# A change to a kernel

A Trainium2 kernel in Tile for eight cores. Each change is traced through the code before it is run; then its result is given, and at the end why.

## The inputs

From the reference program:

~~~python
D_MODEL = 1024
BATCH = 1
SEQ = 1024
DEPTH = 1
GRID_W = 64
CTX_LEN = 256
HEAD_DIM = 64
DIFF_HEADS = 4
DIFF_V_DIM = 2 * HEAD_DIM
GQA_HEADS = 8
GQA_KV_HEADS = 2
MIX_WIDTH = DIFF_HEADS * DIFF_V_DIM + GQA_HEADS * HEAD_DIM
IN_SIZES = (DIFF_HEADS * 2 * HEAD_DIM, DIFF_HEADS * 2 * HEAD_DIM, DIFF_HEADS * DIFF_V_DIM,
            GQA_HEADS * HEAD_DIM, GQA_KV_HEADS * HEAD_DIM, GQA_KV_HEADS * HEAD_DIM)
IN_WIDTH = sum(IN_SIZES)
ROPE_THETA = 10000.0
Q_BLOCK = 128
N_EXPERTS = 64
N_GROUPS = 8
TOPK_GROUPS = 4
TOP_K = 8
EXPERT_DIM = 256
SHARED_DIM = 256
ROUTED_SCALE = 2.5
EXPERT_BLOCK = 256
N_MOD = 6
EPS = 1e-6
kernel_name = "hybrid_diffattn_gqa_moe_dit_block"
_drawn_inputs = setup_float32
def setup_float32(seed: int = 0) -> dict:
    key = jax.random.key(0)
    ks = jax.random.split(key, 32)
    f32 = jnp.float32
    def nrm(k, shape, scale):
        return jax.random.normal(k, shape, f32) * scale
    def gain(k, shape):
        return 1.0 + 0.1 * jax.random.normal(k, shape, f32)
    L, D = DEPTH, D_MODEL
    return {
        "x": nrm(ks[0], (BATCH, SEQ, D), 1.0),
        "c": nrm(ks[1], (BATCH, D), 1.0),
        "ctx": nrm(ks[2], (BATCH, CTX_LEN, D), 1.0),
        "c_ctx": nrm(ks[3], (D,), 1.0),
        "w_mod": nrm(ks[4], (L, D, N_MOD * D), D ** -0.5),
        "b_mod": nrm(ks[5], (L, N_MOD * D), 0.02),
        "g_pre_mix": gain(ks[6], (L, D)),
        "g_post_mix": gain(ks[7], (L, D)),
        "w_in": nrm(ks[8], (L, D, IN_WIDTH), D ** -0.5),
        "q_norm_g": gain(ks[9], (L, HEAD_DIM)),
        "k_norm_g": gain(ks[10], (L, HEAD_DIM)),
        "lambda_q1": nrm(ks[11], (L, HEAD_DIM), 0.1),
        "lambda_k1": nrm(ks[12], (L, HEAD_DIM), 0.1),
        "lambda_q2": nrm(ks[13], (L, HEAD_DIM), 0.1),
        "lambda_k2": nrm(ks[14], (L, HEAD_DIM), 0.1),
        "subln_g": gain(ks[15], (L, DIFF_V_DIM)),
        "w_out": nrm(ks[16], (L, MIX_WIDTH, D), MIX_WIDTH ** -0.5),
        "g_pre_ffn": gain(ks[17], (L, D)),
        "g_post_ffn": gain(ks[18], (L, D)),
        "w_router": nrm(ks[19], (L, D, N_EXPERTS), D ** -0.5),
        "router_bias": nrm(ks[20], (L, N_EXPERTS), 0.01),
        "w_exp_gate": nrm(ks[21], (L, N_EXPERTS, D, EXPERT_DIM), D ** -0.5),
        "w_exp_up": nrm(ks[22], (L, N_EXPERTS, D, EXPERT_DIM), D ** -0.5),
        "w_exp_down": nrm(ks[23], (L, N_EXPERTS, EXPERT_DIM, D), EXPERT_DIM ** -0.5),
        "w_sh_gate": nrm(ks[24], (L, D, SHARED_DIM), D ** -0.5),
        "w_sh_up": nrm(ks[25], (L, D, SHARED_DIM), D ** -0.5),
        "w_sh_down": nrm(ks[26], (L, SHARED_DIM, D), SHARED_DIM ** -0.5),
    }
def setup_float32(seed=0):
    import zlib
    import numpy as np
    out = dict(_drawn_inputs(seed))
    spreads = {}
    factors = {}
    for name, (base, spread) in spreads.items():
        noise = np.random.default_rng([zlib.crc32(name.encode()), seed]).standard_normal(out[name].shape)
        drawn = base * np.exp(spread * noise) if base else spread * noise
        out[name] = __import__('jax').numpy.asarray(drawn.astype(out[name].dtype))
    for name, factor in factors.items():
        out[name] = (out[name] * factor).astype(out[name].dtype)
    return out
def setup_inputs():
    return {k: jnp.asarray(v).astype(jnp.bfloat16) for k, v in setup_float32(0).items()}
~~~

## The kernel

This version passes the check below. Parts that the changes do not touch are left out, as marked.

~~~python
from contextlib import ExitStack
import numpy as np
import concourse.bass as bass
from concourse import mybir
BF = mybir.dt.bfloat16
FH = mybir.dt.float16
F32 = mybir.dt.float32
I32 = mybir.dt.int32
ACT = mybir.ActivationFunctionType
ALU = mybir.AluOpType
AX = mybir.AxisListType
ET = mybir.EngineType
RG = [list(range(8))]
EPS = 1e-6
NXB = 5
NXM = 8
NXW = 3
PADROWS = 128
BOUND = 480.0
NEARLY = 3
NMID = 6
DEPTH = 3
NP = 10
def input_shard_spec():
    return {}
def _rope_tables():
    tok = np.arange(1024)
    pos = np.stack([tok // 64, tok % 64]).astype(np.float32)
    freq = (10000.0 ** (-np.arange(16, dtype=np.float32) / 16)).astype(np.float32)
    cos = np.zeros((128, 1024), np.float32)
    sin = np.zeros((128, 1024), np.float32)
    rot = np.zeros((128, 128), np.float32)
    for p in range(128):
        d = p % 64
        ang = (pos[d // 32] * freq[d % 16]).astype(np.float32)
        cos[p] = np.cos(ang)
        sin[p] = np.sin(ang)
        if d % 32 < 16:
            rot[p + 16, p] = -1.0
        else:
            rot[p - 16, p] = 1.0
    return cos, sin, rot
def kernel(tc, ins, outs):
    nc = tc.nc
    out = outs[0]
    es = ExitStack()
    with es:
        _body(tc, nc, ins, out, es)
def _body(tc, nc, ins, out, es):
    PE, DVE, SC, GP, SY = nc.tensor, nc.vector, nc.scalar, nc.gpsimd, nc.sync
    pid = nc.partition_id(engines=[ET.SP, ET.Activation, ET.Pool, ET.DVE])
    cos_np, sin_np, rot_np = _rope_tables()
    ident_np = np.eye(128, dtype=np.float32)
    tri_np = np.triu(np.ones((128, 128), np.float32), 1)
    blk_np = np.zeros((128, 128), np.float32)
    blk_np[:64, :64] = 1
    blk_np[64:, 64:] = 1
    ones_np = np.ones((128, 128), np.float32)
    iop_np = np.tile(np.arange(128, dtype=np.float32)[None] + 1, (128, 1))
    c16 = np.concatenate([ident_np, tri_np, ones_np, rot_np, iop_np, cos_np, sin_np], 1).astype(np.float16)
    import ml_dtypes
    cbf = np.concatenate([ident_np, blk_np], 1).astype(ml_dtypes.bfloat16)
    p_ = np.arange(128, dtype=np.float32)[:, None]
    tokid = (np.arange(8, dtype=np.float32)[None] * 128 + p_ + 1)
    c32 = np.concatenate([
        tokid,
        1025.0 + p_,
        np.tile(np.arange(8, dtype=np.float32)[None] * 8, (128, 1)),
        np.ones((128, 64), np.float32),
    ], 1).astype(np.float32)
    c16_d = nc.inline_tensor(c16, name="c16tab")
    cbf_d = nc.inline_tensor(cbf, name="cbftab")
    c32_d = nc.inline_tensor(c32, name="c32tab")
    pid_d = nc.inline_tensor(np.tile(np.arange(8, dtype=np.float32)[:, None], (1, 128)), name="pidtab")
    per = es.enter_context(tc.sbuf_pool(name="per", bufs=1))
    es_a = ExitStack()
    atp = es_a.enter_context(tc.sbuf_pool(name="atp", bufs=1))
    pp = es_a.enter_context(tc.sbuf_pool(name="pp", bufs=NP))
    dr = es.enter_context(tc.tile_pool(name="dr", bufs=1, space=bass.MemoryType.DRAM))
    es_f = ExitStack()
    fr = es_f.enter_context(tc.sbuf_pool(name="front", bufs=1))
    tmp = es_f.enter_context(tc.sbuf_pool(name="ftmp", bufs=3))
    es_x = ExitStack()
    fx = es_x.enter_context(tc.sbuf_pool(name="fx", bufs=1))
    xst = es_x.enter_context(tc.sbuf_pool(name="xst", bufs=5))
    xnp = es_x.enter_context(tc.sbuf_pool(name="xnp", bufs=3))
    x_t = ins["x"].rearrange("o (t p) d -> p (o t) d", p=128)
    ctx_t = ins["ctx"].rearrange("o (t p) d -> p (o t) d", p=128)
    wmod = ins["w_mod"].rearrange("o (p k) n -> p (o k) n", p=128)
    bmod = ins["b_mod"]
    win = ins["w_in"].rearrange("o (k p) n -> p (o k) n", p=128)
    cv = fr.tile([128, 8, 2], BF, name="cv")
    wm1 = fx.tile([128, 8, 256], BF, name="wm1")
    bm1 = fr.tile([128, 2], BF, name="bm1")
    gpre = fr.tile([128, 8], BF, name="gpre")
    c16t = fr.tile([128, 640 + 2048], FH, name="c16t")
    cbft = per.tile([128, 256], BF, name="cbft")
    c32t = per.tile([128, c32.shape[1]], F32, name="c32t")
    qkg = fr.tile([128, 2], BF, name="qkg")
    wraw = fr.tile([128, 8, 448], BF, name="wraw")
    wm2 = fr.tile([128, 8, 512], BF, name="wm2")
    bm2 = fr.tile([128, 512], BF, name="bm2")
    gvec = fr.tile([128, 3, 1024], BF, name="gvec")
    gmx = fr.tile([128, 2, 64], BF, name="gmx")
    xown = atp.tile([128, 1024], BF, name="xown")
    sublc = atp.tile([128, 1], BF, name="sublc")
    rbias = per.tile([128, 64], BF, name="rbias")
    lamv = atp.tile([128, 4, 64], BF, name="lamv")
    wout = atp.tile([128, 8, 1024], BF, name="wout")
    wrt = per.tile([128, 8, 64], BF, name="wrt")
    wshg = per.tile([128, 8, 512], BF, name="wshg")
    wshd = per.tile([128, 2, 1024], BF, name="wshd")
    ident = per.tile([128, 128], FH, name="ident")
    tri = per.tile([128, 128], FH, name="tri")
    ones = per.tile([128, 128], FH, name="ones")
    iop = per.tile([128, 128], FH, name="iop")
    SC.dma_start(out=cv[:, :, 0], in_=ins["c"].rearrange("o (p k) -> p (o k)", p=128))
    xsb = []
    xsrc = [x_t[:, 2 * i:2 * i + 2, :] for i in range(4)] + [ctx_t]
    for i in range(5):
        xsb.append(xst.tile([128, 2, 1024], BF, name="xt"))
    def ldx(i):
        SY.dma_start(out=xsb[i][:], in_=xsrc[i][:, :, :])
    SY.dma_start(out=cv[:, :, 1], in_=ins["c_ctx"].rearrange("(p k) -> p k", p=128))
    SY.dma_start(out=wm1[:], in_=wmod[:, :, bass.ds(pid * 256, 256)])
    SY.dma_start(out=ident[:], in_=c16_d[:, 0:128])
    SY.dma_start(out=c32t[:], in_=c32_d[:, :])
    with nc.allow_non_contiguous_dma(reason="small per-partition vectors"):
        SY.dma_start(out=bm1[:], in_=bmod[:, bass.ds(pid * 256, 256)].rearrange("o (g p) -> p (o g)", p=128))
        SY.dma_start(out=gpre[:], in_=ins["g_pre_mix"].rearrange("o (k p) -> p (o k)", p=128))
    ldx(0)
    ldx(1)
    rot = c16t[:, 384:512]
    cosT = c16t[:, 640:1664]
    sinT = c16t[:, 1664:2688]
    identb = cbft[:, 0:128]
    blk2 = cbft[:, 128:256:64]
    tokid_t = c32t[:, 0:8]
    padrow_t = c32t[:, 8:9]
    g8_t = c32t[:, 9:17]
    one_t = c32t[:, 17:81]
    weg = ins["w_exp_gate"].rearrange("o e (k p) n -> p (o e) k n", p=128)
    weu = ins["w_exp_up"].rearrange("o e (k p) n -> p (o e) k n", p=128)
    wed = ins["w_exp_down"].rearrange("o e (k p) n -> p (o e) k n", p=128)
    hd = dr.tile([1024 + PADROWS, 1024], FH, name="hd")
    acc = dr.tile([1024 + PADROWS, 1024], BF, name="acc")
    zt = per.tile([128, 1024], BF, name="zt")
    GP.memset(zt[:], 0.0)
    ps_es = ExitStack()
    pmm = ps_es.enter_context(tc.psum_pool(name="pmm", bufs=1))
    ssp = pmm.tile([128, 512], F32, name="m0")
    psx_es, psb_es = ExitStack(), ExitStack()
    pmx = psx_es.enter_context(tc.psum_pool(name="pmx", bufs=1))
    psf = psx_es.enter_context(tc.psum_pool(name="psf", bufs=2))
    pbb = psb_es.enter_context(tc.psum_pool(name="pbb", bufs=1, side="right"))
    def bank_of(name):
        return pools[name[0]].tile([128, 512], F32, name=name)
    pools = {"x": pmx, "b": pbb, "m": pmm}
    es_ms = ExitStack()
    es_ms.enter_context(tc.manual_schedule(engines={ET.PE, ET.DVE, ET.Activation, ET.Pool, ET.SP}))
    V = atp.tile([128, 10, 194], FH, name="V")
    GP.memset(V[:, :, 0:1], 1.0)
    GP.memset(V[:, :, 193:194], 1.0)
    sall = fr.tile([128, 5, 4], F32, name="sall")
    DVE.memset(sall[:], 0.0)
    g32 = fr.tile([128, 2], F32, name="g32")
    DVE.memset(g32[0:64, :], 1.0)
    csil = fr.tile([128, 8, 2], FH, name="csil")
    epst = per.tile([128, 4], F32, name="epst")
    DVE.memset(epst[:], EPS)
    mhalf = per.tile([128, 4], F32, name="mhalf")
    GP.memset(mhalf[:], -0.5)
    dum = fr.tile([128, 4], F32, name="dum")
    SC.activation(dum[:, 0:1], epst[:, 0:1], ACT.Silu)
# ... lines 175 to 181 left out
    m1 = fr.tile([128, 2, 2], F32, name="m1")
# ... lines 183 to 185 left out
    ldx(3)
    SY.dma_start(out=wraw[:, :, 128:192], in_=win[:, :, bass.ds(pid * 64 + 512, 64)])
    SY.dma_start(out=wraw[:, :, 192:256], in_=win[:, :, bass.ds((pid // 4) * 64 + 2048, 64)])
    SY.dma_start(out=wraw[:, :, 0:64], in_=win[:, :, bass.ds(pid * 64, 64)])
    SY.dma_start(out=wraw[:, :, 64:128], in_=win[:, :, bass.ds(pid * 64 + 1536, 64)])
    ldx(4)
    with nc.allow_non_contiguous_dma(reason="small per-partition vectors"):
# ... lines 193 to 196 left out
    SY.dma_start(out=cbft[:], in_=cbf_d[:, :])
    SY.dma_start(out=wraw[:, :, 256:384], in_=win[:, :, bass.ds((pid // 2) * 128 + 1024, 128)])
    SY.dma_start(out=wraw[:, :, 384:448], in_=win[:, :, bass.ds((pid // 4) * 64 + 2176, 64)])
    pidf = per.tile([128, 1], F32, name="pidf")
    with nc.allow_non_contiguous_dma(reason="small per-partition vectors"):
        SY.dma_start(out=pidf[:], in_=pid_d[bass.ds(pid, 1), :].rearrange("o p -> p o"))
    SY.dma_start(out=gmx[:, 0, :], in_=ins["q_norm_g"][0, :].partition_broadcast(128))
    SY.dma_start(out=gmx[:, 1, :], in_=ins["k_norm_g"][0, :].partition_broadcast(128))
    SY.dma_start(out=wm2[:], in_=wmod[:, :, bass.ds(pid * 512 + 2048, 512)])
    SY.dma_start(out=bm2[:], in_=bmod[0, bass.ds(pid * 512 + 2048, 512)].partition_broadcast(128))
    for i, n in enumerate(["g_post_mix", "g_pre_ffn", "g_post_ffn"]):
        SY.dma_start(out=gvec[:, i, :], in_=ins[n][0, :].partition_broadcast(128))
    for i, n in enumerate(["lambda_q1", "lambda_k1", "lambda_q2", "lambda_k2"]):
        SY.dma_start(out=lamv[:, i, :], in_=ins[n][0, :].partition_broadcast(128))
    with nc.allow_non_contiguous_dma(reason="small per-partition vectors"):
        SY.dma_start(out=sublc[:], in_=ins["subln_g"].rearrange("o d -> d o"))
    SY.dma_start(out=xown[:], in_=ins["x"][0, bass.ds(pid * 128, 128), :])
    SY.dma_start(out=rbias[:], in_=ins["router_bias"][0, :].partition_broadcast(128))
    SY.dma_start(out=tri[:], in_=c16_d[:, 128:256])
# ... lines 216 to 222 left out
    tc.add_manual_dep(w0.ins, m1i.ins.name, mybir.DependencyInfo(mybir.DependencyClass.Sync, mybir.DependencyReason.DATA),
                      reason="the exchange goes first")
    ev1 = fr.tile([128, 8, 4], F32, name="ev1")
    with tc.collective(replica_groups=RG, shared_outs=[ev1[:]], sems=1) as cc:
        (r,) = cc.sems
        n = cc.remote_dma_broadcast_einops(ev1[:], m1[:].rearrange("p a b -> p (a b)"), remote_sem=r,
                                           repeat="R p f -> S p R f")
        cc.wait_inc(r, n, acquire=[ev1[:]])
    shv = ev1[:, 0:4, :].rearrange("p r (g v) -> p (r g) v", g=2)
    scv = ev1[:, 4:8, :].rearrange("p r (g v) -> p (r g) v", g=2)
    xnT = fr.tile([128, 8, 1280], FH, name="xnT")
    ssx = fr.tile([128, 10], F32, name="ssx")
    rsx = fr.tile([128, 10], F32, name="rsx")
    junk = fx.tile([128, 1024], BF, name="junk")
    junk2 = fx.tile([128, 1024], BF, name="junk2")
    def xsq(i, j, act):
        t = 2 * i + j
        if act:
            SC.activation(junk[:], xsb[i][:, j, :], ACT.Square, accum_out=ssx[:, t:t + 1])
        else:
            DVE.tensor_tensor_reduce(out=junk2[:], in0=xsb[i][:, j, :], in1=xsb[i][:, j, :], op0=ALU.mult, op1=ALU.add,
                                     scale=1.0, scalar=0.0, accum_out=ssx[:, t:t + 1])
    def xr(i):
        sl = slice(2 * i, 2 * i + 2)
        SC.activation(rsx[:, sl], ssx[:, sl], ACT.Sqrt, scale=1.0 / 1024, bias=epst[:, 0:1])
    def xa(i):
        xsq(i, 0, True)
        xsq(i, 1, i == 3)
        xr(i)
    def xb(i):
        xrec(i)
        xt_(xn_(i))
    def xrec(i):
        sl = slice(2 * i, 2 * i + 2)
        DVE.reciprocal(rsx[:, sl], rsx[:, sl])
    def xn_(i):
        r = []
        for j in range(2):
            t = 2 * i + j
            xn = xnp.tile([128, 1024], FH, name="xn")
            DVE.tensor_scalar(xn[:], xsb[i][:, j, :], rsx[:, t:t + 1], None, ALU.mult)
            r.append((t, xn))
        return r
    def xt_(xns):
        for t, xn in xns:
            pt = psf.tile([128, 8, 128], FH, name="pt")
            for k in range(8):
                PE.transpose(pt[:, k, :], xn[:, k * 128:(k + 1) * 128], ident[:])
            pts.append((t, pt))
    pts = []
    def xc():
        while pts:
            xc1(SC.copy if pts[0][0] % 2 else DVE.tensor_copy)
    def xc1(f):
        t, pt = pts.pop(0)
        f(xnT[:, :, t * 128:(t + 1) * 128], pt[:])
    qT = atp.tile([128, 1024], FH, name="qT")
    kT = atp.tile([128, 1280], FH, name="kT")
    Wx = fr.tile([128, 8, 448], FH, name="Wx")
    Wc = fr.tile([128, 8, 320], FH, name="Wc")
    cosg, rotg = [], []
    qkb = fr.tile([128, 4], F32, name="qkb")
    F_ = [None] * 5
    C_ = {}
    def qM(i, bank, halves=(0, 1)):
        (dst, W, c0, bias, tok0, n, which, rope, slot) = CH[i]
        if 0 in halves:
            C_[i] = dict(p=bank_of(bank))
        for h in halves:
            for k in range(4 * h, 4 * h + 4):
                PE.matmul(C_[i]["p"][:, 0:n], lhsT=W[:, k, c0:c0 + 128], rhs=xnT[:, k, tok0:tok0 + n], start=(k == 0), stop=(k == 7))
    def qf(i):
        (dst, W, c0, bias, tok0, n, which, rope, slot) = CH[i]
        f = tmp.tile([128, 512], FH, name="f")
        SC.activation(f[:, 0:n], C_[i]["p"][:, 0:n], ACT.Identity, bias=bias)
        C_[i]["f"] = f
    def sq(i):
        (dst, W, c0, bias, tok0, n, which, rope, slot) = CH[i]
        f = C_[i]["f"]
        C_[i]["sq"] = tmp.tile([128, 512], BF, name="sq")
        DVE.tensor_tensor(out=C_[i]["sq"][:, 0:n], in0=f[:, 0:n], in1=f[:, 0:n], op=ALU.mult)
    def t1(i):
        (dst, W, c0, bias, tok0, n, which, rope, slot) = CH[i]
        C_[i]["t1"] = tmp.tile([128, 512], FH, name="t1")
        GP.tensor_tensor(out=C_[i]["t1"][:, 0:n], in0=C_[i]["f"][:, 0:n], in1=cosg[which][:, tok0:tok0 + n], op=ALU.mult)
    def rp(i, bank=None):
        (dst, W, c0, bias, tok0, n, which, rope, slot) = CH[i]
        if rope:
            C_[i]["rp"] = bank_of(bank)
            PE.matmul(C_[i]["rp"][:, 0:n], lhsT=rotg[which][:], rhs=C_[i]["f"][:, 0:n], start=True, stop=True)
        for t in range(n // 128):
            PE.matmul(ssp[:, 8 * slot + 2 * t:8 * slot + 2 * t + 2], lhsT=C_[i]["sq"][:, t * 128:(t + 1) * 128], rhs=blk2,
                      start=True, stop=True)
    def sv(i):
        nt, slot = CH[i][5] // 128, CH[i][8]
        return nt, slot, ssp[:, 8 * slot:8 * slot + 2 * nt].rearrange("p (t u) -> p t u", u=2)
    def qa(i):
        nt, slot, v = sv(i)
        C_[i]["q4"] = tmp.tile([128, 4], F32, name="q4")
        SC.activation(C_[i]["q4"][:, 0:nt], v[:, :, 1], ACT.Sqrt, scale=1.0 / 64, bias=epst[:, 0:1])
    def rec(i):
        nt, slot, v = sv(i)
        C_[i]["r4"] = tmp.tile([128, 4], FH, name="r4")
        with nc.allow_low_precision("q and k are held in float16"):
            DVE.reciprocal(C_[i]["r4"][:, 0:nt], C_[i]["q4"][:, 0:nt])
        DVE.tensor_copy(sall[:, slot, 0:nt], v[:, :, 0])
    def qp(i):
        nt, slot, v = sv(i)
        q4 = tmp.tile([128, 4], F32, name="q4")
        C_[i]["r4"] = tmp.tile([128, 4], FH, name="r4")
        DVE.tensor_scalar(q4[:, 0:nt], v[:, :, 1], 1.0 / 64, EPS, ALU.mult, ALU.add)
        GP.tensor_tensor(out=C_[i]["r4"][:, 0:nt], in0=q4[:, 0:nt], in1=mhalf[:, 0:nt], op=ALU.pow)
        DVE.tensor_copy(sall[:, slot, 0:nt], v[:, :, 0])
    def t2(i):
        (dst, W, c0, bias, tok0, n, which, rope, slot) = CH[i]
        c = C_[i]
        d = dst[:, tok0:tok0 + n]
        if rope:
            t2 = tmp.tile([128, 512], FH, name="t2")
            DVE.tensor_tensor(out=t2[:, 0:n], in0=c["rp"][:, 0:n], in1=sinT[:, tok0:tok0 + n], op=ALU.mult)
            DVE.tensor_tensor(out=d, in0=c["t1"][:, 0:n], in1=t2[:, 0:n], op=ALU.add)
        else:
            DVE.tensor_scalar(d, c["f"][:, 0:n], g32[:, which:which + 1], None, ALU.mult)
    def qr(i, bank):
        F = bank_of(bank)
        for t in range(CH[i][5] // 128):
            PE.matmul(F[:, t * 128:(t + 1) * 128], lhsT=C_[i]["r4"][:, t:t + 1].to_broadcast([128, 128]), rhs=ident[:],
                      start=True, stop=True)
        C_[i]["F"] = F
    def qz(i):
        (dst, W, c0, bias, tok0, n, which, rope, slot) = CH[i]
        d = dst[:, tok0:tok0 + n]
        DVE.tensor_tensor(out=d[64:128, :], in0=d[64:128, :], in1=C_[i]["F"][64:128, 0:n], op=ALU.mult)
    def v_mm(t):
        W, off, v = (Wx, 256, 0) if t < 8 else (Wc, 128, 1)
        p = C_["v"] = bank_of("m1")
        for u in range(2):
            for k in range(8):
                PE.matmul(p[:, u * 192:(u + 1) * 192], lhsT=xnT[:, k, (t + u) * 128:(t + u + 1) * 128], rhs=W[:, k, off:off + 192],
                          start=(k == 0), stop=(k == 7))
    def v_ev(t):
        DVE.tensor_tensor(out=V[:, t:t + 2, 1:193], in0=C_["v"][:, 0:384].rearrange("p (u c) -> p u c", u=2),
                          in1=vb[:, int(t >= 8), :].unsqueeze(1).to_broadcast([128, 2, 192]), op=ALU.add)
    CH = {
# ... lines 367 to 372 left out
    def warm(n):
        w = bank_of("x0")
        for i in range(n):
            PE.matmul(w[:], lhsT=wm1[:, 0, 0:128], rhs=wm1[:, 0:2, :].rearrange("p k n -> p (k n)"), start=True, stop=True)
# ... lines 377 to 380 left out
    sc1 = fr.tile([128, 8, 2], F32, name="sc1")
    DVE.scalar_tensor_tensor(sc1[:], scv, 1.0, gpre[:].unsqueeze(2).to_broadcast([128, 8, 2]), ALU.add, ALU.mult)
    sh16 = fr.tile([128, 8, 2], FH, name="sh16")
# ... lines 384 to 392 left out
    for k in range(8):
        if k % 2:
            DVE.tensor_scalar(Wx[:, k, 128:256], wraw[:, k, 128:256], sc1[:, k, 0:1], None, ALU.mult)
        else:
            GP.tensor_scalar(Wx[:, k, 128:256], wraw[:, k, 128:256], sc1[:, k, 0:1], 0.0, ALU.mult, ALU.add)
    xc()
    bp = bank_of("b0")
# ... lines 400 to 404 left out
    for k in range(8):
        if k % 2:
            DVE.tensor_scalar(Wx[:, k, 0:128], wraw[:, k, 0:128], sc1[:, k, 0:1], None, ALU.mult)
        else:
            GP.tensor_scalar(Wx[:, k, 0:128], wraw[:, k, 0:128], sc1[:, k, 0:1], 0.0, ALU.mult, ALU.add)
    GP.tensor_copy(g32[64:128, :], qkg[64:128, :])
    def scale_W(eng, W, w0, r0, n, v, ks):
        for k in ks:
            if eng is GP:
                GP.tensor_scalar(W[:, k, w0:w0 + n], wraw[:, k, r0:r0 + n], sc1[:, k, v:v + 1], 0.0, ALU.mult, ALU.add)
            else:
                DVE.tensor_scalar(W[:, k, w0:w0 + n], wraw[:, k, r0:r0 + n], sc1[:, k, v:v + 1], None, ALU.mult)
    mix = atp.tile([128, 8, 128], FH, name="mix")
    mixg = atp.tile([128, 8, 64], FH, name="mixg")
    Ps, Os, at_es = {}, {}, ExitStack()
    def S(i):
        qc, kt = divmod(i, 10)
        s = pss.tile([128, 2, 512], F32, name="s")
        for u in range(2):
            PE.matmul(s[:, u, :], lhsT=kT[64 * u:64 * u + 64, kt * 128:(kt + 1) * 128],
                      rhs=qT[64 * u:64 * u + 64, qc * 512:(qc + 1) * 512], start=True, stop=True)
        Ps[i] = pp.tile([128, 2, 512], BF, name="P")
        SC.activation(Ps[i][:], s[:], ACT.Exp, scale=0.125)
    def O(i):
        qc, kt = divmod(i, 10)
        if kt == 0:
            Os[qc] = [bank_of(b)[:].rearrange("p (j c) -> p j c", j=2) for b in (("m0", "m1") if qc else ("o0", "o1"))]
        P = Ps.pop(i)
        for j in range(4):
            o = Os[qc][j // 2][:, j % 2, :]
            PE.matmul(o[:, 0:129], lhsT=P[:, 0, j * 128:(j + 1) * 128], rhs=V[:, kt, 0:129],
                      start=(kt == 0 and j % 2 == 0), stop=(kt == 9), skip_group_check=True)
            PE.matmul(o[:, 129:194], lhsT=P[:, 1, j * 128:(j + 1) * 128], rhs=V[:, kt, 129:194],
                      start=False, stop=(kt == 9), skip_group_check=True)
    def norm(qc):
        for h in range(2):
            o = Os[qc][h]
            rc = atp.tile([128, 2, 2], F32, name=f"rc{qc}{h}")
            sl = slice(4 * qc + 2 * h, 4 * qc + 2 * h + 2)
            DVE.reciprocal(rc[:, :, 0:1], o[:, :, 0:1])
            DVE.reciprocal(rc[:, :, 1:2], o[:, :, 193:194])
            DVE.tensor_tensor(out=mix[:, sl, :], in0=o[:, :, 1:129], in1=rc[:, :, 0:1].to_broadcast([128, 2, 128]), op=ALU.mult)
            DVE.tensor_tensor(out=mixg[:, sl, :], in0=o[:, :, 129:193], in1=rc[:, :, 1:2].to_broadcast([128, 2, 64]), op=ALU.mult)
# ... lines 448 to 452 left out
    for i in (1, 0):
        cg = fr.tile([128, 1024], FH, name=f"cosg{i}")
        rg = fr.tile([128, 128], FH, name=f"rotg{i}")
# ... lines 456 to 478 left out
    bvs = fr.tile([128, 4], FH, name="bvs")
# ... lines 480 to 483 left out
    x4 = xn_(4)
    scale_W(GP, Wx, 256, 256, 192, 0, range(5))
    qM("K1", "m1", (1,))
    qa("Q0")
# ... lines 488 to 498 left out
    vb = fr.tile([128, 2, 192], F32, name="vb")
    SC.copy(vb[:], bv[:, 0:384].rearrange("p (v c) -> p v c", v=2))
    t1("K1")
    scale_W(GP, Wx, 256, 256, 192, 0, range(5, 8))
    qr("Q0", "m1")
    xt_(x4[1:])
# ... lines 505 to 516 left out
    def add_slots(pool, slots):
        for e in reversed(slots):
            wgu[e] = pool.tile([128, 8, 512], BF, name=f"wgu{e}")
            wd[e] = pool.tile([128, 2, 1024], BF, name=f"wd{e}")
    def load_expert(slot, ex):
        return [
            SY.dma_start(out=wgu[slot][:, :, 0:256], in_=weg[:, bass.ds(ex, 1)].rearrange("p e k n -> p (e k) n")),
            SY.dma_start(out=wgu[slot][:, :, 256:512], in_=weu[:, bass.ds(ex, 1)].rearrange("p e k n -> p (e k) n")),
            SY.dma_start(out=wd[slot][:], in_=wed[:, bass.ds(ex, 1)].rearrange("p e k n -> p (e k) n")),
        ]
    def after(later, earlier):
        tc.add_manual_dep(later.ins, earlier.ins.name,
                          mybir.DependencyInfo(mybir.DependencyClass.Sync, mybir.DependencyReason.DATA), reason="queue order")
    add_slots(es_l.enter_context(tc.sbuf_pool(name="late1", bufs=1, reuse_waits="tile", side="right")), range(NEARLY))
    load_expert(0, pid * 8)
    marks = per.tile([128, 4], F32, name="marks")
    def mark(c):
        return GP.memset(marks[:, c:c + 1], 0.0)
    def zero_acc(qs, first=None):
        for q in qs:
            d = SY.dma_start(out=accv[:, q, :], in_=zt[:])
            if first is not None:
                after(d, first)
# ... lines 540 to 543 left out
    scale_W(DVE, Wc, 0, 128, 128, 1, range(4))
    scale_W(GP, Wc, 128, 256, 192, 1, range(2))
    qp("K1")
    t2("K1")
    scale_W(DVE, Wc, 0, 128, 128, 1, range(4, 8))
    scale_W(GP, Wc, 128, 256, 192, 1, range(2, 6))
    v_mm(0)
    qf("Q1")
# ... lines 552 to 567 left out
    qp("KC")
    scale_W(GP, Wc, 128, 256, 192, 1, range(6, 8))
    v_mm(2)
    S(5)
# ... lines 572 to 583 left out
    m2c = fr.tile([128, 4], FH, name="m2c")
# ... lines 585 to 589 left out
    m2 = fr.tile([128, 512], FH, name="m2")
    m2i = DVE.tensor_tensor(out=m2[:], in0=mp2[:], in1=bm2[:], op=ALU.add)
    ev2 = atp.tile([128, 8, 512], FH, name="ev2")
    with tc.collective(replica_groups=RG, shared_outs=[ev2[:]], sems=1) as cc:
        (r,) = cc.sems
        n = cc.remote_dma_broadcast_einops(ev2[:], m2[:], remote_sem=r, repeat="R p f -> S p R f")
        mod_out = mark(3)
        cc.wait_inc(r, n, acquire=[ev2[:]])
    ev2v = ev2[:].rearrange("p (a b) f -> p a (b f)", a=4)
    G1 = atp.tile([128, 1024], FH, name="G1")
    S2 = atp.tile([128, 1024], FH, name="S2")
    G2 = per.tile([128, 1024], FH, name="G2")
    SH2 = ev2v[:, 1, :]
    for e in range(1, NEARLY):
        for d in load_expert(e, pid * 8 + e):
            after(d, mod_out)
    SY.dma_start(out=hd[1024:, :], in_=zt[:].bitcast(FH))
# ... lines 607 to 624 left out
    lm = atp.tile([128, 8], F32, name="lm")
    lj = atp.tile([128, 64], F32, name="lj")
# ... lines 627 to 633 left out
    sub8 = atp.tile([128, 1], F32, name="sub8")
# ... lines 635 to 642 left out
    norm(0)
    GP.tensor_tensor(out=G1[:], in0=ev2v[:, 0, :], in1=gvec[:, 0, :], op=ALU.mult)
    GP.tensor_scalar(S2[:], ev2v[:, 2, :], 1.0, None, ALU.add)
    GP.tensor_tensor(out=S2[:], in0=S2[:], in1=gvec[:, 1, :], op=ALU.mult)
    GP.tensor_tensor(out=G2[:], in0=ev2v[:, 3, :], in1=gvec[:, 2, :], op=ALU.mult)
    S(14)
    O(10)
# ... lines 650 to 656 left out
    nq = fr.tile([128, 24], F32, name="nq")
    DVE.tensor_scalar(nq[:, 0:20], sall[:].rearrange("p a b -> p (a b)"), BOUND, None, ALU.is_ge)
    gm2 = fr.tile([128, 2], F32, name="gm2")
# ... lines 660 to 662 left out
    bad16 = fr.tile([128, 1], FH, name="bad16")
# ... lines 664 to 666 left out
    badi = per.tile([128, 1], I32, name="badi")
# ... lines 668 to 678 left out
    with tc.If(badv > 0):
        with ExitStack() as ea:
            pw = ea.enter_context(tc.sbuf_pool(name="slow", bufs=2, reuse_waits="tile"))
            ps1 = ea.enter_context(tc.psum_pool(name="sps", bufs=1))
            with tc.For_i(0, 8, 1) as qt:
                qs_ = pw.tile([128, 128], FH, name="qs")
                DVE.tensor_copy(qs_[:], qT[:, bass.ds(qt * 128, 128)])
                for u in range(2):
                    s = ps1.tile([128, 1280], F32, name="s")
# ... lines 688 to 690 left out
                    m = pw.tile([128, 2], F32, name="m")
                    DVE.reduce_max(m[:, 0:1], s[:], axis=AX.X)
                    DVE.tensor_scalar(m[:, 1:2], m[:, 0:1], -0.125, None, ALU.mult)
                    P = pw.tile([128, 1280], FH, name="P")
                    SC.activation(P[:], s[:], ACT.Exp, scale=0.125, bias=m[:, 1:2])
                    PT = pw.tile([128, 10, 128], FH, name="PT")
                    for h in range(2):
                        pt = ps1.tile([128, 5, 128], FH, name="pt")
# ... lines 699 to 702 left out
                    o = ps1.tile([128, 256], F32, name="o")
# ... lines 704 to 708 left out
    es_mm = ExitStack()
    es_mm.enter_context(tc.manual_schedule(engines={ET.PE, ET.DVE, ET.Activation, ET.Pool, ET.SP}))
    pe_es = ExitStack()
    wk = pe_es.enter_context(tc.sbuf_pool(name="wk", bufs=1, reuse_waits="tile"))
# ... lines 713 to 716 left out
    st = per.tile([128, 24], F32, name="st")
    bank = psb.tile([128, 512], F32, name="tabbank")
    def warm(n):
        for _ in range(n):
            PE.matmul(bank[:], lhsT=identb, rhs=wshg[:, 0, :], start=True, stop=True)
    warm(1)
    SC.activation(st[:, 20:21], bank[:, 0:1], ACT.Sqrt, scale=0.0, bias=epst[:, 0:1])
    bank = psb.tile([128, 512], F32, name="tabbank")
    warm(5)
    mixall = atp.tile([128, 8, 128], FH, name="mixall")
    mixgall = atp.tile([128, 8, 64], FH, name="mixgall")
    with tc.collective(replica_groups=RG, shared_outs=[mixall[:], mixgall[:]], sems=1) as cc:
        (r,) = cc.sems
        n = cc.remote_dma_broadcast_einops(mixall[:], mix[:], remote_sem=r, rearrange="R p S f -> S p R f")
        n += cc.remote_dma_broadcast_einops(mixgall[:], mixg[:], remote_sem=r, rearrange="R p S f -> S p R f")
        mixed_out = mark(0)
        cc.wait_inc(r, n, acquire=[mixall[:], mixgall[:]])
    mv = mixall[:].rearrange("p (h u) f -> p h u f", u=2)
    pt = ps.tile([128, 8, 128], FH, name="ptm")
    mixT = wk.tile([128, 8, 128], FH, name="mixT")
    for k in range(4, 8):
        PE.transpose(pt[:, k, :], mixgall[:, 2 * k - 8:2 * k - 6, :].rearrange("p a b -> p (a b)"), ident[:])
    dd = wk.tile([128, 4, 128], F32, name="dd")
# ... lines 740 to 742 left out
    for e in range(NEARLY, NMID):
        for d in load_expert(e, pid * 8 + e):
            after(d, mixed_out)
    zero_acc(range(3), mixed_out)
    sqj = wk.tile([128, 512], BF, name="sqj")
# ... lines 748 to 753 left out
    DVE.reciprocal(st[:, 4:8], st[:, 4:8])
    hf = [slice(0, 512), slice(512, 1024)]
    ao = [ps.tile([128, 512], F32, name=f"ao{h}") for h in range(2)]
    warm(4)
    mixed = wk.tile([128, 4, 128], FH, name="mixed")
    ptd = ps.tile([128, 4, 128], FH, name="ptn")
    for h in range(2):
        for k in range(4, 8):
            PE.matmul(ao[h][:], lhsT=mixT[:, k, :], rhs=wout[:, k, hf[h]], start=(k == 4), stop=False)
        if h == 0:
            for g in range(4):
# ... lines 765 to 767 left out
    aG = wk.tile([128, 1024], F32, name="aG")
    x1 = per.tile([128, 1024], F32, name="x1")
    x1S = aG
    h2 = wk.tile([128, 1024], FH, name="h2")
    for h in range(2):
        for k in range(4):
            PE.matmul(ao[h][:], lhsT=mixT[:, k, :], rhs=woutd[:, k, hf[h]], start=False, stop=(k == 3))
        SC.activation(sqj[:], ao[h][:], ACT.Square, accum_out=st[:, 8 + h:9 + h])
        DVE.tensor_tensor(out=aG[:, hf[h]], in0=ao[h][:], in1=G1[:, hf[h]], op=ALU.mult)
    def rstd(c):
        DVE.tensor_tensor(out=st[:, c:c + 1], in0=st[:, c:c + 1], in1=st[:, c + 1:c + 2], op=ALU.add)
        SC.activation(st[:, c + 1:c + 2], st[:, c:c + 1], ACT.Sqrt, scale=1.0 / 1024, bias=epst[:, 0:1])
        DVE.reciprocal(st[:, c + 2:c + 3], st[:, c + 1:c + 2])
        return st[:, c + 2:c + 3]
    r1 = rstd(8)
    warm(20)
    for h in range(2):
        DVE.scalar_tensor_tensor(x1[:, hf[h]], aG[:, hf[h]], r1, xown[:, hf[h]], ALU.mult, ALU.add)
        SC.activation(sqj[:], x1[:, hf[h]], ACT.Square, accum_out=st[:, 11 + h:12 + h])
    DVE.tensor_tensor(out=x1S[:, hf[0]], in0=x1[:, hf[0]], in1=S2[:, hf[0]], op=ALU.mult)
    DVE.tensor_tensor(out=st[:, 11:12], in0=st[:, 11:12], in1=st[:, 12:13], op=ALU.add)
    SC.activation(st[:, 12:13], st[:, 11:12], ACT.Sqrt, scale=1.0 / 1024, bias=epst[:, 0:1])
    SC.activation(st[:, 21:22], epst[:, 0:1], ACT.Sigmoid)
    DVE.tensor_tensor(out=x1S[:, hf[1]], in0=x1[:, hf[1]], in1=S2[:, hf[1]], op=ALU.mult)
    r2 = st[:, 13:14]
    DVE.reciprocal(r2, st[:, 12:13])
    h2T = mixT
    pt2 = [ps.tile([128, 4, 128], FH, name=n) for n in ("ptm", "ptn")]
    for h in range(2):
        DVE.scalar_tensor_tensor(h2[:, hf[h]], x1S[:, hf[h]], r2, SH2[:, hf[h]], ALU.mult, ALU.add)
        for k in range(4):
            PE.transpose(pt2[h][:, k, :], h2[:, (4 * h + k) * 128:(4 * h + k + 1) * 128], ident[:])
    def send_h2(cc, h):
        return cc.remote_dma_broadcast_einops(hd[0:1024, hf[h]], h2[:, hf[h]], remote_sem=cc.sems[h], repeat="R p f -> S (R p) f")
    wall = per.tile([128, 8, 64], FH, name="wall")
    with tc.collective(replica_groups=RG, shared_outs=[hd[0:1024, hf[0]], hd[0:1024, hf[1]], wall[:]], sems=3) as cc:
        n = send_h2(cc, 0)
        for h in range(2):
            (DVE.tensor_copy if h else SC.copy)(h2T[:, 4 * h:4 * h + 4, :], pt2[h][:])
        lg = ps.tile([128, 512], F32, name="lg")
        for k in range(8):
            PE.matmul(lg[:, 0:64], lhsT=h2T[:, k, :], rhs=wrt[:, k, :], start=(k == 0), stop=(k == 7))
        sg = wk.tile([128, 64], F32, name="sg")
        SC.activation(sg[:], lg[:, 0:64], ACT.Sigmoid)
        ss = wk.tile([128, 64], F32, name="ss")
        DVE.tensor_tensor(out=ss[:], in0=sg[:], in1=rbias[:], op=ALU.add)
        g8 = wk.tile([128, 8, 8], F32, name="g8")
        for g in range(8):
            DVE.max(g8[:, g, :], ss[:, 8 * g:8 * g + 8])
        gs = wk.tile([128, 8], F32, name="gs")
        DVE.tensor_tensor(out=gs[:], in0=g8[:, :, 0], in1=g8[:, :, 1], op=ALU.add)
        gsort = wk.tile([128, 8], F32, name="gsort")
        DVE.max(gsort[:], gs[:])
        gm = wk.tile([128, 8], F32, name="gm")
        DVE.tensor_scalar(gm[:], gs[:], gsort[:, 3:4], -1e30, ALU.is_lt, ALU.mult)
        msk = wk.tile([128, 8, 8], F32, name="msk")
        DVE.tensor_tensor(out=msk[:], in0=ss[:].rearrange("p (g e) -> p g e", g=8),
                          in1=gm[:].unsqueeze(2).to_broadcast([128, 8, 8]), op=ALU.add)
        t8 = wk.tile([128, 8], F32, name="t8")
        DVE.max(t8[:], msk[:].rearrange("p g e -> p (g e)"))
        wsel = wk.tile([128, 64], F32, name="wsel")
# ... lines 829 to 831 left out
        wS = wk.tile([128, 64], FH, name="wS")
        DVE.tensor_scalar(wS[:], wsel[:], st[:, 15:16], 2.5, ALU.mult, ALU.mult)
        nw = cc.remote_dma_broadcast_einops(wall[:], wS[:], remote_sem=cc.sems[2], repeat="R p f -> S p R f")
        send_h2(cc, 1)
        zero_acc(range(3, 6), mark(1))
        cc.wait_inc(cc.sems[2], nw, acquire=[wall[:]])
        for h in range(2):
            cc.wait_inc(cc.sems[h], n, acquire=[hd[0:1024, hf[h]]])
    sgu = ps.tile([128, 512], F32, name="lg")
    for k in range(8):
        PE.matmul(sgu[:], lhsT=h2T[:, k, :], rhs=wshg[:, k, :], start=(k == 0), stop=(k == 7))
    ssil = wk.tile([128, 256], F32, name="ssil")
    SC.activation(ssil[:], sgu[:, 0:256], ACT.Silu)
    sact = wk.tile([128, 256], BF, name="sact")
    DVE.tensor_tensor(out=sact[:], in0=sgu[:, 256:512], in1=ssil[:], op=ALU.mult)
    pa = ps.tile([128, 2, 128], BF, name="pa")
    for k in range(2):
        PE.transpose(pa[:, k, :], sact[:, k * 128:(k + 1) * 128], identb)
    sactT = per.tile([128, 2, 128], BF, name="sactT")
    DVE.tensor_copy(sactT[:], pa[:])
    warm(7)
    psa_es.close()
# ... lines 854 to 860 left out
    wgu += [xw.tile([128, 8, 512], BF, name=f"wgux{e}") for e in range(NXW)]
    wd += [xw.tile([128, 2, 1024], BF, name=f"wdx{e}") for e in range(NXW)]
    pm_es = ExitStack()
    pm = pm_es.enter_context(tc.psum_pool(name="pm", bufs=2))
    py = pm_es.enter_context(tc.psum_pool(name="py", bufs=2))
    NB = 8 + NXM
    pj = pm_es.enter_context(tc.psum_pool(name="pj", bufs=1))
    jkm = pj.tile([128, 512], F32, name="jkm")
    bank = psb.tile([128, 512], F32, name="tabbank")
    cpl, tbs = bank[:, 0:64], bank[:, 128:128 + 2 * NB]
    cnt = py.tile([128, 512], F32, name="y")[:, 0:64]
    tw = tabp.tile([128, 8, NB, 2], FH, name="tw")
    GP.tensor_copy(tw[:, :, :, 0], tokid_t.unsqueeze(2).to_broadcast([128, 8, NB]))
    gnum = tabp.tile([128, 8], F32, name="gnum")
    GP.tensor_scalar(gnum[:], g8_t, pidf[:], 0.0, ALU.add, ALU.add)
    ML = tabp.tile([128, 8, 8], FH, name="ML")
    wloc = wall[:, :, bass.ds(pid * 8, 8)]
    DVE.tensor_scalar(ML[:], wloc, 0.0, None, ALU.is_gt)
    ML2 = ML[:].rearrange("p j e -> p (j e)")
    MA = tabp.tile([128, 512], FH, name="MA")
# ... lines 881 to 886 left out
    lo1 = tabp.tile([128, 8, NB], F32, name="lo1")
    DVE.scalar_tensor_tensor(lo1[:, :, 0:8], cpl.rearrange("p (j e) -> p j e", j=8), 1.0, ML[:], ALU.add, ALU.mult)
    DVE.tensor_copy(tw[:, :, 0:8, 1], wloc)
    idx = per.tile([128, NB], I32, name="idx")
    wts = per.tile([128, NB], F32, name="wts")
    tf = tabp.tile([128, NB], F32, name="tf")
    oph = {}
    def onehot(b):
        oph[b] = ohp.tile([128, 8, 128], FH, name="oph")
        DVE.tensor_tensor(out=oph[b][:], in0=iop[:].unsqueeze(1).to_broadcast([128, 8, 128]),
                          in1=lo1[:, :, b:b + 1].to_broadcast([128, 8, 128]), op=ALU.is_equal)
    def table(b):
        for j in range(8):
            PE.matmul(tbs[:, 2 * b:2 * b + 2], lhsT=oph[b][:, j, :], rhs=tw[:, j, b, :], start=(j == 0), stop=(j == 7),
                      skip_group_check=True)
    def finish(b):
        DVE.tensor_scalar(tf[:, b:b + 1], tbs[:, 2 * b:2 * b + 1], 0.0, padrow_t, ALU.is_equal, ALU.mult)
        DVE.scalar_tensor_tensor(idx[:, b:b + 1], tf[:, b:b + 1], -1.0, tbs[:, 2 * b:2 * b + 1], ALU.add, ALU.add)
        return DVE.tensor_copy(wts[:, b:b + 1], tbs[:, 2 * b + 1:2 * b + 2])
    hgs, hgT, aTs, gus = {}, {}, {}, {}
    def gather(b):
        hgs[b] = mo.tile([128, 1024], FH, name="hg")
        GP.indirect_dma_start(out=hgs[b][:], out_offset=None, in_=hd[:],
                              in_offset=bass.IndirectOffsetOnAxis(ap=idx[:, b:b + 1], axis=0))
    def sT(b):
        tp = pm.tile([128, 8, 128], FH, name="tp")
        for k in range(8):
            PE.transpose(tp[:, k, :], hgs[b][:, k * 128:(k + 1) * 128], ident[:])
        hgT[b] = mo.tile([128, 8, 128], FH, name="hgT")
        DVE.tensor_copy(hgT[b][:], tp[:])
    def sU(b, ws):
        gu = pm.tile([128, 4, 128], F32, name="gu")
        for c in range(4):
            for k in range(8):
                PE.matmul(gu[:, c, :], lhsT=wgu[ws][:, k, c * 128:(c + 1) * 128], rhs=hgT[b][:, k, :], start=(k == 0), stop=(k == 7),
                          skip_group_check=True)
        sl = mo.tile([128, 2, 128], F32, name="sl")
        SC.activation(sl[:], gu[:, 0:2, :], ACT.Silu)
        gus[b] = gu, sl
    def sM(b):
        gu, sl = gus.pop(b)
        aTs[b] = mo.tile([128, 2, 128], BF, name="aT")
        DVE.tensor_tensor(out=aTs[b][:], in0=gu[:, 2:4, :], in1=sl[:], op=ALU.mult)
    def sY(b, ws, both=False):
        ys = mo.tile([128, 1024], BF, name="ys")
        y = [py.tile([128, 512], F32, name="y") for _ in range(2)]
# ... lines 933 to 935 left out
        for h in range(2):
            if h and both:
                DVE.tensor_scalar(ys[:, 512:1024], y[h][:], wts[:, b:b + 1], None, ALU.mult)
            else:
                SC.activation(ys[:, h * 512:(h + 1) * 512], y[h][:], ACT.Copy, scale=wts[:, b:b + 1])
        GP.indirect_dma_start(out=acc[:], out_offset=bass.IndirectOffsetOnAxis(ap=idx[:, b:b + 1], axis=0),
                              in_=ys[:], in_offset=None, compute_op=ALU.add)
    def slot(b):
        return b if b < 8 + NXW else b - 8 - NXW
    xs = tabp.tile([128, 6, 64], F32, name="xs")
    nbi = tabp.tile([128, 64], I32, name="nbi")
    xv = tabp.tile([128, 4, NXM], F32, name="xv")
    gidi = tabp.tile([128, NXM], I32, name="gidi")
    ovi = tabp.tile([128, 1], I32, name="ovi")
    def ranges():
        DVE.tensor_scalar(nbi[:], cnt, 127.0, None, ALU.add)
        DVE.tensor_scalar(nbi[:], nbi[:], 7, None, ALU.logical_shift_right)
        DVE.tensor_scalar(xs[:, 0, :], nbi[:], -1.0, 0.0, ALU.add, ALU.max)
        DVE.tensor_tensor_scan(xs[:, 1, :], one_t, xs[:, 0, :], 0.0, ALU.mult, ALU.add)
    def numbers(m0, n):
        m = slice(m0, m0 + n)
        DVE.tensor_tensor(out=le[:, 0:n, :], in0=xs[:, 1:2, :].to_broadcast([128, n, 64]),
                          in1=gnum[:, m].unsqueeze(2).to_broadcast([128, n, 64]), op=ALU.is_le)
        DVE.tensor_reduce(out=xv[:, 0, m], in_=le[:, 0:n, :], axis=AX.X, op=ALU.add)
        DVE.tensor_scalar(gidi[:, m], xv[:, 0, m], 63.0, None, ALU.min)
    def levels(m0, n):
        m = slice(m0, m0 + n)
        DVE.tensor_tensor(out=le[:, 0:n, :], in0=le[:, 0:n, :], in1=xs[:, 0:1, :].to_broadcast([128, n, 64]), op=ALU.mult)
        DVE.tensor_reduce(out=xv[:, 1, m], in_=le[:, 0:n, :], axis=AX.X, op=ALU.add)
        DVE.scalar_tensor_tensor(xv[:, 2, m], gnum[:, m], 1.0, xv[:, 1, m], ALU.add, ALU.subtract)
        DVE.tensor_scalar(xv[:, 3, m], xv[:, 0, m], 63.5, 1000.0, ALU.is_ge, ALU.mult)
        DVE.tensor_tensor(out=xv[:, 2, m], in0=xv[:, 2, m], in1=xv[:, 3, m], op=ALU.add)
        DVE.tensor_scalar(xv[:, 2, m], xv[:, 2, m], 128.0, None, ALU.mult)
    R1 = tabp.tile([128, 512], F32, name="R1")
    R1v = R1[:].rearrange("p (j e) -> p j e", j=8)
    le = tabp.tile([128, NXM, 64], F32, name="le")
    why = "the value is a clamped expert number"
    def expert_registers(m0, n):
        return nc.values_load_multi_w_load_instructions(gidi[0:1, m0:m0 + n], engines=(ET.SP, ET.Pool), min_val=0, max_val=63,
                                                        skip_runtime_bounds_check_because=why)[1]
    def columns(m, g):
        GP.tensor_scalar(lo1[:, :, 8 + m], R1v[:, :, bass.ds(g, 1)].rearrange("p j o -> p (j o)"), xv[:, 2, m:m + 1], 0.0,
                         ALU.subtract, ALU.add)
        GP.tensor_copy(tw[:, :, 8 + m, 1], wall[:, :, bass.ds(g, 1)].rearrange("p j o -> p (j o)"))
    def warmy(n):
        for _ in range(n):
            PE.matmul(jkm[:], lhsT=tri[:], rhs=MA[:], start=True, stop=True)
    def load_pieces(w, e):
        for c in range(2):
            for k in range(2):
                src = (weg, weu)[c][:, e, 4 * k:4 * k + 4].rearrange("p e k n -> p (e k) n")
                queue.append(SY.dma_start(out=wgu[w][:, 4 * k:4 * k + 4, 256 * c:256 * c + 256], in_=src))
        for k in range(2):
            queue.append(SY.dma_start(out=wd[w][:, k:k + 1, :], in_=wed[:, e, k:k + 1].rearrange("p e k n -> p (e k) n")))
        for i in range(len(queue) - 6, len(queue)):
            after(queue[i], queue[i - DEPTH])
    def load_extra(m):
        load_pieces(slot(8 + m), bass.ds(gids[m], 1))
    NBS = 8 + NXB
    onehot(0)
    table(0)
    cpa = py.tile([128, 512], F32, name="y")
    PE.matmul(cpa[:], lhsT=tri[:], rhs=MA[:], start=True, stop=False, skip_group_check=True)
    for d in range(1, 8):
        PE.matmul(cpa[:, 64 * d:512], lhsT=ones[:], rhs=MA[:, 0:512 - 64 * d], start=False, stop=(d == 7), skip_group_check=True)
    finish(0)
    gather(0)
    onehot(1)
    table(1)
    ranges()
    finish(1)
    gather(1)
    gathered = mark(2)
    zero_acc(range(6, 9), gathered)
    queue += [gathered] * DEPTH
    for e in range(NMID, 8):
        load_pieces(e, bass.ds(pid * 8 + e, 1))
    numbers(0, NXB)
    gids = expert_registers(0, NXB)
    for m in range(NXW):
        load_extra(m)
    warmy(9)
    onehot(2)
    table(2)
    finish(2)
    gather(2)
    sT(0)
    onehot(3)
    for b in range(NBS):
        sU(b, slot(b))
        if 0 < b and b + 3 < NBS:
            table(b + 3)
        if b + 1 < NBS:
            sT(b + 1)
        sM(b)
        if b == 0:
            table(3)
            DVE.scalar_tensor_tensor(R1[:], cpa[:], 1.0, MA[:], ALU.add, ALU.mult)
        if b + 3 < NBS:
            finish(b + 3)
            gather(b + 3)
        if 0 <= b - 3 < NXB:
            columns(b - 3, gids[b - 3])
        if 0 < b < NBS - 1:
            sY(b - 1, slot(b - 1))
        if b == NBS - 2:
            sY(b, slot(b))
        if b + 4 < NBS:
            onehot(b + 4)
        if b == 2:
            levels(0, NXB)
        if 1 <= b <= NXB - NXW:
            load_extra(NXW + b - 1)
        if b == 6:
            DVE.tensor_scalar(ovi[:], xs[:, 1, 63:64], 8.0 * NXB + 0.5, None, ALU.is_ge)
        if b == 9:
            ovv = nc.values_load(ovi[0:1, 0:1], min_val=0, max_val=1, skip_runtime_bounds_check_because="a comparison gives 0 or 1")
    sY(NBS - 1, slot(NBS - 1), True)
    es_mm.close()
    with tc.If(ovv > 0):
        numbers(NXB, NXM - NXB)
        levels(NXB, NXM - NXB)
        gidx = expert_registers(NXB, NXM - NXB)
        for m in range(NXB, NXM):
            b = 8 + m
            load_expert(slot(b), gidx[m - NXB])
            columns(m, gidx[m - NXB])
            onehot(b)
            table(b)
            finish(b)
            gather(b)
            sT(b)
            sU(b, slot(b))
            sM(b)
            sY(b, slot(b))
    pm_es.close()
    mo_es.close()
    pb_es.close()
    es_l.close()
    fin = es.enter_context(tc.sbuf_pool(name="fin", bufs=1, reuse_waits="tile"))
    pf = es.enter_context(tc.psum_pool(name="pf", bufs=1))
    es.enter_context(tc.manual_schedule(engines={ET.PE, ET.DVE, ET.Activation, ET.Pool, ET.SP}))
    hf = [slice(0, 512), slice(512, 1024)]
    ya = [fin.tile([128, 8, 512], BF, name=f"ya{h}") for h in range(2)]
    yo = [pf.tile([128, 512], F32, name=f"yo{h}") for h in range(2)]
    jk = pf.tile([128, 512], F32, name="jk")
    with tc.collective(replica_groups=RG, shared_outs=[ya[0][:], ya[1][:]], sems=2) as cc:
        for h in range(2):
            n = cc.remote_dma_broadcast_einops(ya[h][:], acc[0:1024, hf[h]], remote_sem=cc.sems[h],
                                               rearrange="R (S p) f -> S p R f")
        for h in range(2):
            for k in range(2):
                PE.matmul(yo[h][:], lhsT=sactT[:, k, :], rhs=wshd[:, k, hf[h]], start=(k == 0), stop=False)
        for i in range(36):
            PE.matmul(jk[:], lhsT=identb, rhs=wshd[:, 0, 0:512], start=True, stop=True)
            if i == 0:
                SC.activation(st[:, 20:21], jk[:, 0:1], ACT.Sqrt, scale=0.0, bias=epst[:, 0:1])
                jk = pf.tile([128, 512], F32, name="jk2")
        for h in range(2):
            cc.wait_inc(cc.sems[h], n, acquire=[ya[h][:]])
    sqf = fin.tile([128, 512], BF, name="sqf")
    ot = fin.tile([128, 1024], F32, name="ot")
    ob = fin.tile([128, 1024], BF, name="obf")
    oall = fin.tile([128, 8, 1024], BF, name="oall")
    for h in range(2):
        for q in range(8):
            PE.matmul(yo[h][:], lhsT=identb, rhs=ya[h][:, q, :], start=False, stop=(q == 7))
        SC.activation(sqf[:], yo[h][:], ACT.Square, accum_out=st[:, 16 + h:17 + h])
        DVE.tensor_tensor(out=ot[:, hf[h]], in0=yo[h][:], in1=G2[:, hf[h]], op=ALU.mult)
    DVE.tensor_tensor(out=st[:, 16:17], in0=st[:, 16:17], in1=st[:, 17:18], op=ALU.add)
    SC.activation(st[:, 18:19], st[:, 16:17], ACT.Sqrt, scale=1.0 / 1024, bias=epst[:, 0:1])
    DVE.reciprocal(st[:, 19:20], st[:, 18:19])
    for h in range(2):
        DVE.scalar_tensor_tensor(ob[:, hf[h]], ot[:, hf[h]], st[:, 19:20], x1[:, hf[h]], ALU.mult, ALU.add)
    ov = out.rearrange("o (r p) f -> p (o r) f", p=128)
    with tc.collective(replica_groups=RG, shared_outs=[oall[:]], sems=2) as cc:
        for h in range(2):
            n = cc.remote_dma_broadcast_einops(oall[:, :, hf[h]], ob[:, hf[h]], remote_sem=cc.sems[h], repeat="R p f -> S p R f")
        for h in range(2):
            cc.wait_inc(cc.sems[h], n, acquire=[oall[:, :, hf[h]]])
    for h in range(2):
        (SY if h else SC).dma_start(out=ov[:, :, hf[h]], in_=oall[:, :, hf[h]])
~~~

## The check

Each version is built for the chip and then run in the instruction-level simulator with its race detector on. The run must end, and the outputs must be finite and agree with the reference within bounds. A version can fail by a data race, a semaphore race, a deadlock, NaN or inf, wrong values, a read of memory that it has not written, or a refusal by the build. The simulator fills memory that was never written with NaN and refuses most reads of bytes that still belong to an earlier tile. Tile gives a tile its slot at its first write; tiles of one tag take their slots in the order in which the code first writes them, while other ready work may be reordered; a deadlock over slots is found when the kernel is built. The race detector takes semaphore waits and drains, with what follows from them, as order. Queue order serves between TensorE's matmuls and transposes, except in the row-tile case below; on another engine it does not order a compute instruction's write after an earlier compute instruction's read, whatever the distance. It also counts as data races, when nothing orders them, two engines on one PSUM bank and 32-partition quadrant, reads included; two matmuls from different row tiles of one tiling mode into one bank and quadrant; and two Pool instructions in which different Q7 cores both read or both write the same 16 partitions, the cores being counted from each operand's start partition. A wait on an engine's compute instruction covers its earlier compute instructions. Most reads of SBUF or PSUM bytes last written under another tensor's name are refused, padding included.

## Change 1, to the kernel above

~~~diff
--- before.py
+++ after.py
@@ -2,6 +2,7 @@
 import numpy as np
 import concourse.bass as bass
 from concourse import mybir
+from concourse.libnrt import PhysicalAddress, get_dma_mask_from_physical, logical_to_physical_core_id
 BF = mybir.dt.bfloat16
 FH = mybir.dt.float16
 F32 = mybir.dt.float32
@@ -21,8 +22,15 @@
 NMID = 6
 DEPTH = 3
 NP = 10
+ARMS = 512
+NENG = 8
 def input_shard_spec():
     return {}
+def engines_to(src, dst):
+    reach = get_dma_mask_from_physical(src, dst)
+    bits = [b for b in range(16) if reach >> b & 1][:NENG]
+    assert len(bits) == NENG, bin(reach)
+    return sum(1 << b for b in bits)
 def _rope_tables():
     tok = np.arange(1024)
     pos = np.stack([tok // 64, tok % 64]).astype(np.float32)
@@ -1109,9 +1117,14 @@
         DVE.scalar_tensor_tensor(ob[:, hf[h]], ot[:, hf[h]], st[:, 19:20], x1[:, hf[h]], ALU.mult, ALU.add)
     ov = out.rearrange("o (r p) f -> p (o r) f", p=128)
     with tc.collective(replica_groups=RG, shared_outs=[oall[:]], sems=2) as cc:
-        for h in range(2):
-            n = cc.remote_dma_broadcast_einops(oall[:, :, hf[h]], ob[:, hf[h]], remote_sem=cc.sems[h], repeat="R p f -> S p R f")
-        for h in range(2):
-            cc.wait_inc(cc.sems[h], n, acquire=[oall[:, :, hf[h]]])
+        for arm in tc.SwitchCoreId([ET.Pool], n=ARMS):
+            me = arm.logical
+            root = PhysicalAddress.from_phys(logical_to_physical_core_id(me - me % 8, arm.node_id_4))
+            for h in range(2):
+                cc.remote_dma(oall[:, me % 8, hf[h]], ob[:, hf[h]], remote_sem=cc.sems[h], pid=root.pnc, routing_id=root.rid,
+                              dma_engine_mask=engines_to(arm.pa.phys, root.phys))
+            if me % 8 == 0:
+                for h in range(2):
+                    cc.wait_inc(cc.sems[h], 8 * NENG, acquire=[oall[:, :, hf[h]]])
     for h in range(2):
         (SY if h else SC).dma_start(out=ov[:, :, hf[h]], in_=oall[:, :, hf[h]])
~~~

### Trace

1. The diff, hunk by hunk.
 - Import hunk: three helper names from `concourse.libnrt`. No buffer.
 - Constants hunk: `ARMS = 512`, `NENG = 8`, and `engines_to(src, dst)`, which keeps the first eight set bits of a 16-bit reach mask.
 - Final exchange hunk: the broadcast of `ob` into every core's `oall`, and the two unconditional waits, are removed. A `tc.SwitchCoreId([ET.Pool], n=ARMS)` takes their place. It touches `ob` (128 x 1024 BF), `oall` (128 x 8 x 1024 BF), `cc.sems[0]` and `cc.sems[1]`.
 - Unchanged after it: the two DMAs from `oall` to `ov`, one on SC and one on SY.

2. `engines_to`. The line is `bits = [b for b in range(16) if reach >> b & 1][:NENG]`, followed by `assert len(bits) == NENG`. With a full mask 0xffff the result is 0x00ff. With a narrower mask it is the lowest eight set bits. Are there always eight set bits? The reach helper is not printed. The Trainium skill's page on DMA says that choosing a DMA engine fixes the links traversed, which agrees with a routing mask, but it gives no masks. If a mask has fewer than eight bits, the assert stops the build; nothing printed shows that it does. Open, without a finding.

3. Arms. `me = arm.logical` is a Python number in each arm, and `me - me % 8` is the first core of its group of eight. For me = 0, 3 and 7 the root is core 0. For me = 511 the root is core 504. The kernel is for eight cores, which `RG = [list(range(8))]` puts in one group as cores 0 to 7, so their arms name root 0. The index `oall[:, me % 8, hf[h]]` takes values 0, 3 and 7 in those arms, inside a dimension of 8.

4. Shapes. The destination `oall[:, me % 8, hf[h]]` is [128, 512] BF, and the source `ob[:, hf[h]]` is [128, 512] BF. No cast and no transpose are involved. Both are SBUF operands, and Pool is an engine that issues DMAs. The descriptors leave from one 128-partition tile, 1024 bytes per partition. Legal on its face.

5. Writer of the source. `DVE.scalar_tensor_tensor(ob[:, hf[h]], ...)` writes both halves before the collective, and the send reads `ob` under the same name. Could the switched Pool instructions escape the dependency on DVE? Tile tracks accesses to `ob`, and nothing printed takes the arm out of that tracking. No race is shown here.

6. Semaphore count at the root. Each of eight senders issues one DMA per half, with eight engines in the mask. If each engine posts +1, `sems[0]` climbs to 8 x 8 = 64, and so does `sems[1]`. The wait is `cc.wait_inc(cc.sems[h], 8 * NENG, ...)`, which is 64. The first sender brings 8, the fourth 32, the eighth 64. The Trainium skill says each participating engine's last descriptor is the strongly ordered +1. It also says that for HWDGE the sequencer supplies the rest up to 16. Whether the masked remote form adds such a remainder is not printed; if it did not add it, 64 is the full count and no earlier value can meet the wait. Root's own arm also sends to itself, so the count includes eight senders and not seven. The two halves use separate semaphores, so one half's completions cannot fill the other's count. No shortage is shown.

7. Readiness at the receiver. A remote write into the root's `oall` must not come before the root's earlier tiles at that address are finished. `shared_outs=[oall[:]]` is kept, so the collective's own entry protocol still names the buffer. The lines of that protocol are not printed. No fault is shown.

8. What the removed block carried. Before, every core R sent with `repeat="R p f -> S p R f"`, so every core S received all eight rows of `oall`. Every core then executed `cc.wait_inc(cc.sems[h], n, acquire=[oall[:, :, hf[h]]])`. After the change, the destination of every send is `pid=root.pnc`. On core 0, slots 0 to 7 of `oall` are filled: core 0 sends slot 0, core 3 sends slot 3, core 7 sends slot 7. On core 3, which sends reach its own `oall`? None: its arm sends to core 0, and the other seven arms send to core 0. The same holds for cores 1, 2, 4, 5, 6 and 7.

9. Readers on those seven cores. The trailing lines are `for h in range(2):` and `(SY if h else SC).dma_start(out=ov[:, :, hf[h]], in_=oall[:, :, hf[h]])`. Are they inside the arm, or under `if me % 8 == 0`? Their indentation is that of the outer `with`, after the collective. The switch covers only Pool, and these DMAs are on SC and SY. So all eight cores execute both. On core 3 the SC DMA reads `oall[:, 0:8, 0:512]`, which is 8 x 1024 bytes per partition, and the SY DMA reads the other 8 KiB.

10. Could another line write `oall` on a non-root core first? It is made by `oall = fin.tile([128, 8, 1024], BF, name="obf"...)` in form, with its printed name `"oall"`, and no memset or copy names it. The printed uses are the tile call, the collective, and the final read. `shared_outs` and `acquire` declare a buffer; neither moves bytes into it. So on seven cores no write of `oall` exists.

11. What lies at those addresses? Pool `fin` opens after `pm_es.close()`, `mo_es.close()`, `pb_es.close()` and `es_l.close()`, with `reuse_waits="tile"`. Those closed pools held expert weights, gathered rows and tables, and `fin` is free to take their space. Where an old tile left its bytes, the read is of bytes last written under another name, which is refused. Where nothing was ever written, the bytes are NaN fill and the read is of memory never written. Both cases are one fault: the source is unwritten.

12. Could the check look only at core 0's output? Perhaps the comparison does, and that would be the sense of sending to one root. But the refusal applies to the read itself on each simulated core, before any comparison. Only a simulator that ignores the non-root cores' reads would let it go; nothing printed says so.

13. Correction to step 10: the quoted tile line is `oall = fin.tile([128, 8, 1024], BF, name="oall")`; `"obf"` is the name of `ob`. The conclusion is unchanged, since neither name writes `oall`.

14. Weighing. Sending, shapes and counts (steps 3 to 6) show no fault. Reach masks and the arm's handling by the builder stay open. The fault of steps 8 to 11 is on every schedule: seven cores read an `oall` that nobody wrote there. The forecast is a refused read of unwritten or earlier-tile bytes at the final output DMA on a non-root core; a wrong or NaN output on those cores would come only after it.

Verdict before the run: it reads memory that it has not written, or goes out of bounds (chance of passing: 22 in 100).

### Result

The version read memory that it had not written, or went out of bounds.

~~~text
concourse.bass_interp.WorkerFailure: Worker process crashed during simulation: 2 (exit code 1), 3 (exit code 1), 4 (exit code 1), 6 (exit code 1), 8 (exit code 1)
Worker 2 raised RuntimeError: Attempt to read data for sbuf tensor oall_3055 (id: 312) accessed memory that's potentially conflicting with
- wgux2_1554 (line 869, id: 192)
- wdx0_1555 (line 870, id: 193)
- wdx1_1556 (line 870, id: 194)
~~~

## Trying a fix

Steps 9 and 11 found it: worker 2's `oall_3055` (id 312) is read over bytes of `wgux2_1554`, `wdx0_1555` and `wdx1_1556`. The closing DMAs ignore the root choice; gating them keeps the gather to one root.

~~~diff
--- before.py
+++ after.py
@@ -1083,5 +1083,6 @@
     fin = es.enter_context(tc.sbuf_pool(name="fin", bufs=1, reuse_waits="tile"))
     pf = es.enter_context(tc.psum_pool(name="pf", bufs=1))
-    es.enter_context(tc.manual_schedule(engines={ET.PE, ET.DVE, ET.Activation, ET.Pool, ET.SP}))
+    es_fm = ExitStack()
+    es_fm.enter_context(tc.manual_schedule(engines={ET.PE, ET.DVE, ET.Activation, ET.Pool, ET.SP}))
     hf = [slice(0, 512), slice(512, 1024)]
     ya = [fin.tile([128, 8, 512], BF, name=f"ya{h}") for h in range(2)]
@@ -1127,4 +1128,9 @@
                 for h in range(2):
                     cc.wait_inc(cc.sems[h], 8 * NENG, acquire=[oall[:, :, hf[h]]])
-    for h in range(2):
-        (SY if h else SC).dma_start(out=ov[:, :, hf[h]], in_=oall[:, :, hf[h]])
+    es_fm.close()
+    rooti = fin.tile([128, 1], I32, name="rooti")
+    DVE.tensor_scalar(rooti[:], pidf[:], 0.5, None, ALU.is_lt)
+    rootv = nc.values_load(rooti[0:1, 0:1], min_val=0, max_val=1, skip_runtime_bounds_check_because="a comparison gives 0 or 1")
+    with tc.If(rootv > 0):
+        for h in range(2):
+            (SY if h else SC).dma_start(out=ov[:, :, hf[h]], in_=oall[:, :, hf[h]])
~~~

Only the core with `pid` 0 enters the branch, and its eight rows arrive under the announced counts of 64, so no core reads an unwritten `oall`. The manual schedule closes first, as before `tc.If(ovv > 0)`. The main risk is that the check compares all eight outputs, seven of which stay unwritten. The remote count and the wait across the join may hide a second fault. Chance of passing: 55 in 100.

The patched version passed the check.

The run confirms that the gather, its counts of 64 and the one storing core pass; it was not run on a chip. The patch cures the fault: cores other than the root no longer read `oall`. It gives up the manual schedule over the last two DMAs and adds a value load and a branch. The run does not tell whether closing that schedule was needed, nor who may use the seven `out` copies left unstored.

## Why change 1 failed

By the stated check, most reads of SBUF or PSUM bytes last written under another tensor's name are refused, on whichever core they happen. Before the change the broadcast with `repeat="R p f -> S p R f"` pushed every sender's rows into every core's `oall`, and each core's output DMAs waited for that core's own count. That made the unconditional last lines sound. After the change only the root's arm announces 64. The join pads the other arms' counts up to it, so the last lines do not hang on the seven cores, and the wait brings no rows there.

On a chip the seven cores would store leftover expert weights as `out`. Whether those copies matter depends on which core's output is used, which nothing printed settles.

The trace in hindsight. Steps 8, 9 and 11 decided it, and the message confirms the first case of step 11, old bytes under another name. Step 10's "name="obf"...)" is false for `oall`; step 13 already corrects it. Step 6's 64 assumes one increment per masked engine, which the failing run ended without testing; the patched version kept that count and ran to the end. The reach of at least eight engines (step 2) is settled for these runs, since the build passed the assert. Step 7's entry protocol rests on lines not printed, but the patched version met no fault there. Step 8's word "executed" is loose: `wait_inc` only declares a count that this core's later accesses to `oall` wait for. Of step 12, the refusal on non-root cores is borne out, and the patched version passed although seven cores store no `out`.

To carry over. When a broadcast into every core is narrowed to one receiver, check every later reader of that buffer on the other cores: it needs its own write there, or must not run there.
